# A change to a kernel

A Trainium2 kernel in raw Bass for eight cores. Each change is traced through the code before it is run; then its result is given, and at the end why.

## The reference

~~~python
import jax, jax.numpy as jnp
from jax import lax
import numpy as np
D_MODEL = 2048
BATCH = 4
SEQ = 8192
DEPTH = 1
DEC_BATCH = 1
DEC_SEQ = 16384
PAST_LEN = 128
GRID_W = 64
NA_KH = 8
NA_KW = 16
H_A = 16
DH_A = 64
D_A = H_A * DH_A
H_B = 16
DH_B = 64
D_B = H_B * DH_B
CHUNK = 128
D_MIX = D_A + D_B
D_IN_MIX = 3 * D_A + 2 * D_B
D_FF = 5632
EPS = 1e-6
kernel_name = "hymba_natten_gmlp_macaron_encoder"
def rmsnorm(x, g):
    x32 = x.astype(jnp.float32)
    y = x32 * lax.rsqrt(jnp.mean(x32 * x32, axis=-1, keepdims=True) + EPS)
    return (y * g.astype(jnp.float32)).astype(x.dtype)
def swiglu(h, w_in, w_out):
    gate, up = jnp.split(h @ w_in, 2, axis=-1)
    return (jax.nn.silu(gate) * up) @ w_out
def neighbourhood_attention(q, k, v, rpb):
    b, t, h, dh = q.shape
    rows = t // GRID_W
    kh = min(NA_KH, rows)
    qg = q.reshape(b, rows, GRID_W, h, dh)
    kg = k.reshape(b, rows, GRID_W, h, dh)
    vg = v.reshape(b, rows, GRID_W, h, dh)
    r = jnp.arange(rows)
    row_start = jnp.clip(r - kh // 2, 0, rows - kh)
    key_rows = row_start[:, None] + jnp.arange(kh)[None, :]
    k_blk = jnp.take(kg, key_rows, axis=1)
    v_blk = jnp.take(vg, key_rows, axis=1)
    c = jnp.arange(GRID_W)
    col_start = jnp.clip(c - NA_KW // 2, 0, GRID_W - NA_KW)
    col_off = c[None, :] - c[:, None]
    col_valid = (c[None, :] >= col_start[:, None]) & (c[None, :] < col_start[:, None] + NA_KW)
    row_off = key_rows - r[:, None]
    ri = (row_off + NA_KH - 1)[:, None, :, None]
    ci = (jnp.clip(col_off, -(NA_KW - 1), NA_KW - 1) + NA_KW - 1)[None, :, None, :]
    bias = rpb[:, ri, ci].astype(jnp.float32)
    bias = jnp.where(col_valid[None, :, None, :], bias, -jnp.inf)
    scale = dh ** -0.5
    s = jnp.einsum('brqhd,brkwhd->bhrqkw', qg, k_blk).astype(jnp.float32) * scale + bias
    p = jax.nn.softmax(s.reshape(b, h, rows, GRID_W, kh * GRID_W), axis=-1)
    p = p.reshape(b, h, rows, GRID_W, kh, GRID_W).astype(v.dtype)
    o = jnp.einsum('bhrqkw,brkwhd->brqhd', p, v_blk)
    return o.reshape(b, t, h * dh)
def spatial_gating(u, g, gate_norm, w_s, b_s):
    b, t, _ = u.shape
    g = rmsnorm(g, gate_norm)
    gc = g.reshape(b, t // CHUNK, CHUNK, H_B, DH_B)
    mixed = jnp.einsum('hpq,bcqhd->bcphd', w_s, gc) + b_s.T[None, None, :, :, None]
    return u * mixed.reshape(b, t, D_B)
def encoder_layer(x, ffn1_norm, ffn1_w_in, ffn1_w_out, mix_norm, w_in_mix, q_norm, k_norm,
                  attn_rpb, gate_norm, w_spatial, b_spatial, out_norm_a, out_norm_b, w_out_mix,
                  ffn2_norm, ffn2_w_in, ffn2_w_out, final_norm):
    b, t, _ = x.shape
    x = x + 0.5 * swiglu(rmsnorm(x, ffn1_norm), ffn1_w_in, ffn1_w_out)
    h = rmsnorm(x, mix_norm)
    z = h @ w_in_mix
    q, k, v, u, g = jnp.split(z, [D_A, 2 * D_A, 3 * D_A, 3 * D_A + D_B], axis=-1)
    q = rmsnorm(q.reshape(b, t, H_A, DH_A), q_norm)
    k = rmsnorm(k.reshape(b, t, H_A, DH_A), k_norm)
    v = v.reshape(b, t, H_A, DH_A)
    a = neighbourhood_attention(q, k, v, attn_rpb)
    sg = spatial_gating(jax.nn.gelu(u, approximate=False), jax.nn.gelu(g, approximate=False),
                        gate_norm, w_spatial, b_spatial)
    o = jnp.concatenate([rmsnorm(a, out_norm_a), rmsnorm(sg, out_norm_b)], axis=-1) @ w_out_mix
    x = x + o
    x = x + 0.5 * swiglu(rmsnorm(x, ffn2_norm), ffn2_w_in, ffn2_w_out)
    return rmsnorm(x, final_norm)
def setup_inputs(seed: int = 0) -> dict:
    key = jax.random.key(seed)
    ks = jax.random.split(key, 22)
    f32 = jnp.float32
    def nrm(k, shape, scale):
        return jax.random.normal(k, shape, f32) * scale
    def gain(k, shape):
        return 1.0 + 0.05 * jax.random.normal(k, shape, f32)
    return {
        "x_prompt": nrm(ks[0], (BATCH, SEQ, D_MODEL), 1.0),
        "x_sample": nrm(ks[1], (DEC_BATCH, DEC_SEQ, D_MODEL), 1.0),
        "ffn1_norm": gain(ks[2], (DEPTH, D_MODEL)),
        "ffn1_w_in": nrm(ks[3], (DEPTH, D_MODEL, 2 * D_FF), D_MODEL ** -0.5),
        "ffn1_w_out": nrm(ks[4], (DEPTH, D_FF, D_MODEL), D_FF ** -0.5),
        "mix_norm": gain(ks[5], (DEPTH, D_MODEL)),
        "w_in_mix": nrm(ks[6], (DEPTH, D_MODEL, D_IN_MIX), D_MODEL ** -0.5),
        "q_norm": gain(ks[7], (DEPTH, DH_A)),
        "k_norm": gain(ks[8], (DEPTH, DH_A)),
        "attn_rpb": nrm(ks[9], (DEPTH, H_A, 2 * NA_KH - 1, 2 * NA_KW - 1), 0.1),
        "gate_norm": gain(ks[10], (DEPTH, D_B)),
        "w_spatial": nrm(ks[11], (DEPTH, H_B, CHUNK, CHUNK), CHUNK ** -0.5),
        "b_spatial": gain(ks[12], (DEPTH, H_B, CHUNK)),
        "out_norm_a": gain(ks[13], (DEPTH, D_A)),
        "out_norm_b": gain(ks[14], (DEPTH, D_B)),
        "w_out_mix": nrm(ks[15], (DEPTH, D_MIX, D_MODEL), D_MIX ** -0.5),
        "ffn2_norm": gain(ks[16], (DEPTH, D_MODEL)),
        "ffn2_w_in": nrm(ks[17], (DEPTH, D_MODEL, 2 * D_FF), D_MODEL ** -0.5),
        "ffn2_w_out": nrm(ks[18], (DEPTH, D_FF, D_MODEL), D_FF ** -0.5),
        "final_norm": gain(ks[19], (DEPTH, D_MODEL)),
    }
def reference(x_prompt, x_sample, ffn1_norm, ffn1_w_in, ffn1_w_out, mix_norm, w_in_mix, q_norm,
              k_norm, attn_rpb, gate_norm, w_spatial, b_spatial, out_norm_a, out_norm_b, w_out_mix,
              ffn2_norm, ffn2_w_in, ffn2_w_out, final_norm):
    def run(x):
        for l in range(DEPTH):
            x = encoder_layer(x, ffn1_norm[l], ffn1_w_in[l], ffn1_w_out[l], mix_norm[l], w_in_mix[l],
                              q_norm[l], k_norm[l], attn_rpb[l], gate_norm[l], w_spatial[l],
                              b_spatial[l], out_norm_a[l], out_norm_b[l], w_out_mix[l],
                              ffn2_norm[l], ffn2_w_in[l], ffn2_w_out[l], final_norm[l])
        return x
    y_prompt = run(x_prompt)
    y_sample = run(x_sample)
    return (y_prompt, y_sample)
~~~

## The kernel

This version passes the check below. Parts that the changes do not touch are left out, as marked.

~~~python
import numpy as np
import concourse.bass as bass
import concourse.mybir as mybir
from concourse.bass_utils import run_bass_kernel_spmd
F32 = mybir.dt.float32
BF16 = mybir.dt.bfloat16
AF = mybir.ActivationFunctionType
ALU = mybir.AluOpType
D = 2048
C = 16
DFF = 5632
HC = 44
T = 512
HT = 448
NEG = -30000.0
EPS = 1e-6
# ... lines 17 to 24 left out
class Res:
    __slots__ = ("w", "r", "name")
    def __init__(self, name=""):
        self.w = None
        self.r = {}
        self.name = name
class Sched:
    NDMA = 24
# ... lines 33 to 51 left out
    def _new_sem(self, e):
        self.semgen[e] += 1
        self.sem[e] = self.nc.alloc_semaphore(f"s_{e}_{self.semgen[e]}")
# ... lines 55 to 78 left out
    def op(self, e, fn, reads=(), writes=()):
        self._deps(e, reads, writes)
        inst = fn(self.eng[e])
        if self.cnt[e] >= self.SEM_MAX:
            self._new_sem(e)
        self.cnt[e] += 1
        inst.then_inc(self.sem[e], 1)
        tok = Tok(e, self.sem[e], self.cnt[e], (e, self.semgen[e]))
        for r in reads:
            r.r[e] = tok
        for w in writes:
            w.w = tok
            w.r = {}
        self.last[e] = tok
        self.n_inst += 1
        return tok
    def dma(self, q, out, in_, reads=(), writes=(), after=None):
        self._deps(q, reads, writes)
        if after is not None:
            self._wait(q, after)
        lo, hi = (0, 8) if q == "sp" else (8, self.NDMA)
        i = self.dma_rr_q.get(q, lo)
        self.dma_rr_q[q] = lo + (i + 1 - lo) % (hi - lo)
        key = ("dma", i)
        if self.dma_cnt[i] > 0:
            self._wait(q, Tok("dma", self.dma_sems[i], self.dma_cnt[i] * 16, key))
        inst = self.eng[q].dma_start(out=out, in_=in_)
        self.dma_cnt[i] += 1
        inst.then_inc(self.dma_sems[i], 16)
        tok = Tok("dma", self.dma_sems[i], self.dma_cnt[i] * 16, key)
        for r in reads:
            r.r[key] = tok
        for w in writes:
            w.w = tok
            w.r = {}
        self.n_inst += 1
        return tok
    def all_tokens(self):
        toks = list(self.last.values())
        for i in range(self.NDMA):
            if self.dma_cnt[i] > 0:
                toks.append(Tok("dma", self.dma_sems[i], self.dma_cnt[i] * 16, ("dma", i)))
# ... lines 121 to 128 left out
    def finish(self):
        toks = self.all_tokens()
        for t in toks:
            if t.kind != "sp":
                self._wait("sp", t)
def build_program(NT, tops, bots):
    nc = bass.Bass("TRN2", target_bir_lowering=False)
    S = Sched(nc)
    NTOK_EXT = NT * T + 512
    def dram_in(name, shape, dt=F32):
        return nc.dram_tensor(name, list(shape), dt, kind="ExternalInput").ap()
    def dram_scr(name, shape, dt):
        return nc.dram_tensor(name, list(shape), dt, kind="Internal").ap()
    xin = dram_in("xin", [NT, 128, C * T])
    xh = dram_in("xh", [128, C * HT])
    w1i = dram_in("w1i", [HC, 128, 4096])
    w1o = dram_in("w1o", [16, 128, 5632])
    wfm = dram_in("wfm", [24, 128, 2048])
    wtm = dram_in("wtm", [4, 128, 8192])
    wmo = dram_in("wmo", [16, 128, 2048])
    w2i = dram_in("w2i", [HC, 128, 4096])
    w2o = dram_in("w2o", [16, 128, 5632])
# ... lines 151 to 157 stand in the diff
    y = nc.dram_tensor("y", [NT, 128, C * T], F32, kind="ExternalOutput").ap()
    win_s = [dram_scr(f"win_s{f}", [HC, 128, 4096], BF16) for f in range(2)]
    wout_s = [dram_scr(f"wout_s{f}", [16, 128, 5632], BF16) for f in range(2)]
    wfm_s = dram_scr("wfm_s", [24, 128, 2048], BF16)
    wtm_s = dram_scr("wtm_s", [4, 128, 8192], BF16)
    wmo_s = dram_scr("wmo_s", [16, 128, 2048], BF16)
    tbl_s = dram_scr("tbl_s", [16, 128, 1600], BF16)
    x1_s = dram_scr("x1_s", [NT, 128, C * T], F32)
    q_s = dram_scr("q_s", [NT, 128, 16, T], BF16)
    sg_s = dram_scr("sg_s", [NT, 128, 8 * T], BF16)
# ... lines 168 to 177 left out
    sg_res = [Res() for _ in range(NT)]
# ... lines 179 to 182 left out
    def view(ar, off, dt, shape):
        n = 1
        for s_ in shape:
            n *= s_
        if dt == F32:
            ap = ar[:, off // 4: off // 4 + n]
        else:
            ap = ar[:, off // 4: off // 4 + n // 2].bitcast(BF16)
        if len(shape) == 2:
            ap = ap.rearrange("p (a b) -> p a b", a=shape[0], b=shape[1])
        elif len(shape) == 3:
            ap = ap.rearrange("p (a b c) -> p a b c", a=shape[0], b=shape[1], c=shape[2])
        return ap
# ... lines 196 to 199 left out
    def ps_get(pool="all"):
        lst = PS_POOLS[pool]
        b = lst[ps_rr[pool] % len(lst)]
        ps_rr[pool] += 1
        return psum[b], ps_res[b]
# ... lines 205 to 208 left out
    HIDA = arena("hida", 45056)
    NG = 11
    WRA = arena("wra", NG * 4096)
    MISC = arena("misc", 37 * 1024)
    def allocator(ar, size):
        off = [0]
        def alloc(dt, shape):
            n = 1
            for s_ in shape:
                n *= s_
            nb = (n * (4 if dt == F32 else 2) + 31) // 32 * 32
            ap = view(ar, off[0], dt, shape)
            off[0] += nb
            assert off[0] <= size, off[0]
            return ap
        return alloc
    calloc = allocator(CONST, 18 * 1024)
    onesf = calloc(F32, [128])
# ... lines 227 to 233 stand in the diff
    epsb = calloc(F32, [1])
    const_res = Res("const")
    X = view(XA, 0, F32, [C, T])
    X_res = [Res(f"x{c}") for c in range(C)]
    Hb = [view(HA, 0, BF16, [C, T]), view(HB, 0, BF16, [C, T])]
    Hb_res = [[Res() for c in range(C)] for _ in range(2)]
# ... lines 240 to 246 stand in the diff
    gran_res = [Res(f"ring{i}") for i in range(NG)]
    gpos = [0]
    def ring_get(nbytes):
        n = (nbytes + 4095) // 4096
        if gpos[0] + n > NG:
# ... lines 252 to 256 left out
    def ring_load(src, dst, key, n):
        ap, rs = ring_get(2 * n)
        if first[0]:
            S.dma("pool", ap, src, writes=rs)
            S.dma("sp", dst, ap, reads=rs, writes=[wr(key)])
        else:
            S.dma("sp", ap, dst, reads=[wr(key)], writes=rs)
        return ap, rs
    malloc = allocator(MISC, 37 * 1024)
    SQ = [malloc(F32, [T]) for _ in range(2)]
    SQ_res = [Res() for _ in range(2)]
    ACC = malloc(F32, [T])
    ACC_res = Res()
    RSTD = malloc(F32, [T])
    RSTD_res = Res()
    STMP = [malloc(F32, [T]) for _ in range(2)]
    STMP_res = [Res() for _ in range(2)]
    SGN = malloc(BF16, [8, T])
# ... lines 275 to 294 stand in the diff
    PT = [valloc_b(BF16, [T]) for _ in range(4)]
    PT_res = [Res() for _ in range(4)]
    RSC = valloc_b(F32, [T])
    RSC_res = Res()
    RDEN = valloc_b(F32, [T])
    RDEN_res = Res()
    A32 = valloc_b(F32, [T])
    A32_res = Res()
    ACCA = valloc_b(F32, [T])
    ACCA_res = Res()
# ... lines 305 to 307 left out
    VP = [halloc(BF16, [8, 128]) for _ in range(3)]
# ... lines 309 to 317 left out
    Xc = [X[:, c, :] for c in range(C)]
    def load_x(i):
        for g in range(4):
# ... lines 321 to 323 left out
            else:
                S.dma("pool", X[:, 4 * g:4 * g + 4, 0:HT],
                      xh[:, g * 4 * HT:(g + 1) * 4 * HT].rearrange("p (a b) -> p a b", a=4, b=HT),
                      writes=X_res[4 * g:4 * g + 4])
    load_x(0)
    S.dma("sp", gv, gv_d, writes=[const_res])
    S.dma("sp", bsT.rearrange("p a b -> p (a b)"), bsT_d, writes=[const_res])
    S.op("dve", lambda e: e.memset(onesf, 1.0), writes=[const_res])
    S.op("dve", lambda e: e.memset(epsb, EPS), writes=[const_res])
    S.op("dve", lambda e: e.memset(blockones, 0.0), writes=[const_res])
    S.op("dve", lambda e: e.memset(blockones[0:64, 0:64], 1.0), writes=[const_res])
# ... lines 335 to 350 stand in the diff
    S.dma("sp", k_s[:, :, NT * T + HT:NTOK_EXT], SGN[:, :, 0:64], reads=[SGN_res], writes=[pad_res])
    S.dma("sp", v_s[NT * T + HT:NTOK_EXT, :], SGN[0:64, 0:4, :].rearrange("p a b -> p (a b)"), reads=[SGN_res],
          writes=[pad_res])
    for i in range(NT):
        for o in range(2):
            S.dma("sp", q_s[i][64 - 64 * o:128 - 64 * o, o::2, :], SGN[64 - 64 * o:128 - 64 * o], reads=[SGN_res],
# ... lines 357 to 359 left out
    deferred = []
# ... lines 361 to 363 left out
    for m in range(16):
        deferred.append((wmo_s[m], wmo[m], ("wmo", m)))
    for j in range(HC):
        deferred.append((win_s[1][j], w2i[j], ("win", 1, j)))
    for m in range(16):
        deferred.append((wout_s[1][m], w2o[m], ("wout", 1, m)))
    conv = {"k": 0}
    def conv_step(tok):
        if conv["k"] < len(deferred):
# ... lines 373 to 387 stand in the diff
        r, rr = rstd or (RSTD, RSTD_res)
        S.op("pe", lambda e: e.matmul(ps[:, 0:w], onesf, a[:, 0:w], start=True, stop=True),
             reads=[ar, const_res], writes=[pr])
        S.op("act", lambda e: e.activation(out=r[:, 0:w], in_=ps[:, 0:w], func=AF.Ln, bias=epsb[:, 0:1],
                                           scale=1.0 / Dn),
# ... lines 393 to 418 stand in the diff
            psu, pru = ps_get()
            for kc in range(16):
                S.op("pe", lambda e, kc=kc: e.matmul(psg[:, 0:W], sv[:, 0, kc, :], H[:, kc, 0:W],
                                                     start=(kc == 0), stop=(kc == 15)),
                     reads=sres + [H_res[kc]], writes=[prg])
            for kc in range(16):
                S.op("pe", lambda e, kc=kc: e.matmul(psu[:, 0:W], sv[:, 1, kc, :], H[:, kc, 0:W],
                                                     start=(kc == 0), stop=(kc == 15)),
                     reads=sres + [H_res[kc]], writes=[pru])
            st, sr = STMP[j % 2], STMP_res[j % 2]
            if rstd is None:
                S.op("act", lambda e: e.activation(out=st[:, 0:W], in_=psg[:, 0:W], func=AF.Silu), reads=[prg], writes=[sr])
            else:
                if j == 0:
                    rstd()
                S.op("dve", lambda e: e.tensor_tensor(out=st, in0=psg, in1=RSTD, op=ALU.mult),
                     reads=[prg, RSTD_res], writes=[sr])
                S.op("act", lambda e: e.activation(out=st, in_=st, func=AF.Silu), reads=[sr], writes=[sr])
                S.op("dve", lambda e: e.tensor_tensor(out=st, in0=st, in1=RSTD, op=ALU.mult),
                     reads=[sr, RSTD_res], writes=[sr])
            tok = S.op("dve", lambda e: e.tensor_tensor(out=HID[:, j, 0:W], in0=st[:, 0:W], in1=psu[:, 0:W], op=ALU.mult),
# ... lines 440 to 446 stand in the diff
            sv = slot.rearrange("p (j col) -> p j col", j=44, col=128)
            ps, pr = ps_get("all" if side is None else "m")
            for j in range(HC):
                S.op("pe", lambda e, j=j: e.matmul(ps[:, 0:W], sv[:, j, :], HID[:, j, 0:W], start=(j == 0),
                                                   stop=(j == HC - 1)),
                     reads=sres + [seg[j // 8]], writes=[pr])
                n += 1
                if side is not None and n % every == 0:
                    next(side, None)
# ... lines 456 to 461 stand in the diff
        W = HT if halo else T
        H, H_res = Hb[i % 2], Hb_res[i % 2]
# ... lines 464 to 494 stand in the diff
                continue
            slot, sres = ring_load(wfm[idx], wfm_s[idx], ("wfm", idx), 2048)
            sv = slot.rearrange("p (kc col) -> p kc col", kc=16, col=128)
            ps, pr = ps_get()
            for kc in range(16):
                S.op("pe", lambda e, kc=kc: e.matmul(ps[:, 0:W], sv[:, kc, :], H[:, kc, 0:W],
                                                     start=(kc == 0), stop=(kc == 15)),
                     reads=sres + [H_res[kc]], writes=[pr])
# ... lines 503 to 515 stand in the diff
            for o in range(2):
                S.dma("pool", q_s[i][64 * o:64 * o + 64, o::2, :], QN[64 * o:64 * o + 64], reads=[seg[1], qz_res[i]],
                      writes=[q_res[i]])
            t0 = 256 + i * T
            S.dma("pool", k_s[:, :, t0:t0 + T], KN, reads=[seg[2]], writes=[kv_res[2 * i + 1], kv_res[2 * i + 2]])
        else:
# ... lines 522 to 553 stand in the diff
            else:
# ... lines 555 to 624 stand in the diff
    BOT = [[(3, 0, 8)], [(2, 0, 8)], [(4, 1, 8), (7, 7, 8)], [(5, 3, 8), (6, 5, 8)], [(0, 0, 2), (1, 0, 4)]]
    cnt = {"s": 0}
    def head_loads(i, h):
        edge = i in tops or i in bots
        kv = kv_res[2 * i:2 * i + 4] + [pad_res]
        c = h // 2
        if h == 0 and edge:
            S.dma("pool", WM[i % 2], wmask_d[:, i * 64:(i + 1) * 64], writes=[WM_res[i % 2]])
        if h % 2 == 0:
            S.dma("pool", KP[c % 2], k_s[:, c, i * T:i * T + 2 * T], reads=kv, writes=[KP_res[c % 2]])
# ... lines 635 to 640 left out
    def attn(i):
# ... lines 642 to 646 left out
        for h in range(16):
# ... lines 648 to 650 left out
            vp, vr = VP[h % 3], VP_res[h % 3]
# ... lines 652 to 654 left out
            for bi, bank in enumerate(banks):
                if bi == 2 and h + 2 < 16:
                    head_loads(i, h + 2)
                pss, prs = ps_get("s")
                k = cnt["s"]
                cnt["s"] += 1
                s32, sr = S32[k % 2], S32_res[k % 2]
                pt, pr = PT[k % 4], PT_res[k % 4]
# ... lines 663 to 684 left out
                def pv(offs=offs, pt=pt, pr=pr, hs=hs, vp=vp, vr=vr, bi=bi, last=bi == len(banks) - 1, c=c, o=o, po=po, qo=qo):
# ... lines 686 to 692 left out
                    if last:
                        S.op("act", lambda e: e.activation(out=RSC[qo:qo + 64, :], in_=pso[qo:qo + 64, :], func=AF.Ln),
                             reads=[pro], writes=[RSC_res])
                        S.op("act", lambda e: e.activation(out=RDEN[po:po + 64, :], in_=RSC[qo:qo + 64, :], func=AF.Exp,
                                                           scale=-1.0), reads=[RSC_res], writes=[RDEN_res])
# ... lines 698 to 700 left out
                        if o == 1:
# ... lines 702 to 707 left out
                            else:
                                sq, sqr = SQ[c % 2], SQ_res[c % 2]
# ... lines 710 to 730 left out
    def stage_b(i):
        pss = {}
# ... lines 733 to 744 left out
        def wout_evac(m):
            psa, pra, psb, prb = pss.pop(m)
            st, sr = STMP[m % 2], STMP_res[m % 2]
# ... lines 748 to 756 left out
        if i > 0:
# ... lines 758 to 765 left out
            nxt = 6
        else:
            nxt = 0
# ... lines 769 to 774 left out
        ffn_in(1, H, H_res, T, False, rstd=lambda: norm_rstd(T, D))
        if i + 1 < NT:
            S.dma("pool", SGN.rearrange("p a b -> p (a b)"), sg_s[i + 1], reads=[sg_res[i + 1]], writes=[SGN_res])
            head_loads(i + 1, 0)
            head_loads(i + 1, 1)
            gen = attn(i + 1)
            ffn_out(1, T, gen)
            for _ in gen:
# ... lines 783 to 795 stand in the diff
    head_loads(0, 1)
    for _ in attn(0):
        pass
    for i in range(NT):
        stage_b(i)
    final_rstd()
    for m in range(16):
        final_apply(NT - 1, m)
    S.finish()
# ... lines 805 to 814 stand in the diff
    for kc in range(64):
        for c in range(64):
            cs = min(max(c - 8, 0), 48)
            if cs <= kc < cs + 16:
                col = rpb[:, :, kc - c + 15]
# ... lines 820 to 828 left out
    return np.concatenate([inner.reshape(16, 128, 576), full.reshape(16, 128, 1024)], axis=2)
def window_mask(grow0, NT, seq_of_row):
    m = np.zeros((2, NT, 8, 8), np.float32)
    for i in range(NT):
        for b in range(8):
            G = grow0 + 8 * i + b
            st, ln = seq_of_row(G)
            rs = min(max(G - 4, st), st + ln - 8)
            for j in range(8):
                for a in range(2):
                    Gk = grow0 + 8 * i + 2 * j + a - 4
                    if rs <= Gk < rs + 8:
                        m[a, i, j, b] = 1.0
    full = np.repeat(m[:, None], 64, axis=1).reshape(128, NT * 64)
    return np.ascontiguousarray(full)
def fm_tiles(xt):
# ... lines 845 to 851 stand in the diff
    if grow0 - 4 >= 0:
        halo[0:256] = x_all[t0 - 256:t0]
    if grow0 + 8 * NT + 3 <= nrows_total:
# ... lines 855 to 861 stand in the diff
def prep_weights(ffn1_norm, ffn1_w_in, ffn1_w_out, mix_norm, w_in_mix, q_norm, k_norm, attn_rpb, gate_norm,
                 w_spatial, b_spatial, out_norm_a, out_norm_b, w_out_mix, ffn2_norm, ffn2_w_in, ffn2_w_out, final_norm):
    f32 = np.float32
    def fm(v, n):
        return np.asarray(v, f32).reshape(n, 128).T
    def win(w):
        return np.ascontiguousarray(np.asarray(w, f32).reshape(16, 128, 2, HC, 128).transpose(3, 1, 2, 0, 4)).reshape(HC, 128, 4096)
    def cols(w, n):
        k = w.shape[0] // 128
        m = w.shape[1] // n
        return np.ascontiguousarray(np.asarray(w, f32).reshape(k, 128, m, n).transpose(2, 1, 0, 3)).reshape(m, 128, k * n)
    gv = np.concatenate([
        fm(ffn1_norm[0], 16), fm(mix_norm[0], 16), fm(ffn2_norm[0], 16), fm(final_norm[0], 16),
        fm(out_norm_a[0], 8), fm(out_norm_b[0], 8),
        np.tile(np.asarray(q_norm[0], f32), 2)[:, None], np.tile(np.asarray(k_norm[0], f32), 2)[:, None]], axis=1)
    ggb = np.broadcast_to(np.asarray(gate_norm[0], f32), (128, 1024))
    wsT = np.asarray(w_spatial[0], f32).transpose(2, 0, 1).reshape(128, 16 * 128)
    bs = np.asarray(b_spatial[0], f32)
    bsT = np.repeat(bs.reshape(8, 2, 128), 64, axis=1).transpose(1, 0, 2).reshape(128, 8 * 128)
    wm = w_in_mix[0]
    return dict(
        w1i=win(ffn1_w_in[0]), w1o=cols(ffn1_w_out[0], 128),
        wfm=cols(np.concatenate([wm[:, 0:2048], wm[:, 3072:4096]], axis=1), 128),
        wtm=cols(np.concatenate([wm[:, 2048:3072], wm[:, 4096:5120]], axis=1), 512),
        wmo=cols(w_out_mix[0], 128), w2i=win(ffn2_w_in[0]), w2o=cols(ffn2_w_out[0], 128),
        tbl=bias_table(np.asarray(attn_rpb[0], f32)),
        gv=np.ascontiguousarray(gv, f32), ggb=np.ascontiguousarray(ggb, f32), wsT=np.ascontiguousarray(wsT),
        bsT=np.ascontiguousarray(bsT))
# ... lines 890 to 893 left out
        for st, ln in seqs:
# ... lines 895 to 903 left out
    if NT not in _PROG:
# ... lines 905 to 912 left out
def kernel(x_prompt, x_sample, **w):
# ... lines 914 to 917 left out
    consts = host_consts()
# ... lines 919 to 926 left out
~~~

## The check

Each version is built for the chip and then run in the instruction-level simulator with its race detector on. The run must end, and the outputs must be finite and agree with the reference within bounds. A version can fail by a data race, a semaphore race, a deadlock, NaN or inf, wrong values, a read of memory that it has not written, or a refusal by the build. The simulator fills memory that was never written with NaN and refuses most reads of bytes that still belong to an earlier tile.

## Change 1, to the kernel above

~~~diff
--- before.py
+++ after.py
@@ -151,7 +151,6 @@
     tbl = dram_in("tbl", [16, 128, 1600])
     gv_d = dram_in("gv", [128, 82])
     ggb_d = dram_in("ggb", [128, 1024])
-    hmask_d = dram_in("hmask", [128, 2048])
     wsT_d = dram_in("wsT", [128, 16 * 128])
     bsT_d = dram_in("bsT", [128, 8 * 128])
     wmask_d = dram_in("wmask", [128, NT * 64])
@@ -227,7 +226,7 @@
     blockones = calloc(F32, [128])
     gv = calloc(F32, [82])
     ggb2 = calloc(F32, [2048])
-    ggbE, ggbO = ggb2[:, 0:1024], ggb2[:, 1024:2048]
+    ggb = ggb2[:, 0:1024]
     wb2 = calloc(F32, [2048])
     wsT = view(wb2, 0, BF16, [16, 128])
     bsT = view(wb2, 4096, F32, [8, 128])
@@ -240,7 +239,9 @@
     XR = [[r] for r in X_res]
     HID = view(HIDA, 0, BF16, [HC, T])
     seg = [Res(f"seg{i}") for i in range(6)]
-    GU = view(HIDA, 0, BF16, [8, T])
+    MIXR = view(HIDA, 0, F32, [T])
+    EPT = view(HIDA, 2048, F32, [T])
+    ACCS = view(HIDA, 4096, F32, [T])
     QN = view(HIDA, 8192, BF16, [8, T])
     KN = view(HIDA, 16384, BF16, [8, T])
     SG = view(HIDA, 24576, F32, [8, T])
@@ -275,20 +276,18 @@
     SGN_res = Res()
     SSQ = malloc(F32, [8])
     SSQ_res = Res()
+    RT = malloc(F32, [4])
+    RT_res = Res()
     WM = [malloc(F32, [64]) for _ in range(2)]
     WM_res = [Res() for _ in range(2)]
     tail_a = malloc(F32, [4096])
     valloc_a = allocator(tail_a, 16384)
     GG = valloc_a(F32, [1024])
     GG_res = Res()
-    GNE = valloc_a(BF16, [1024])
-    GNO = valloc_a(BF16, [1024])
-    GN_res = Res()
-    JUNK, JUNK_res = GNE, GN_res
+    GN = [valloc_a(BF16, [1024]) for _ in range(2)] + [view(HIDA, 40960 + 2048 * k, BF16, [1024]) for k in range(2)]
+    GN_res = [Res(), Res(), seg[5], seg[5]]
     VTOK = [valloc_a(BF16, [8, 4, 64]) for _ in range(2)]
     VTOK_res = [Res() for _ in range(2)]
-    GTMP = STMP[0].rearrange("p (a b) -> p a b", a=4, b=128)
-    GTMP_res = STMP_res[0]
     valloc_b = allocator(tail_a, 16384)
     S32 = [valloc_b(F32, [T]) for _ in range(2)]
     S32_res = [Res() for _ in range(2)]
@@ -335,16 +334,9 @@
     S.op("dve", lambda e: e.memset(blockones[64:128, 64:128], 1.0), writes=[const_res])
     S.op("dve", lambda e: e.tensor_scalar(out=gv[:, 80:81], in0=gv[:, 80:81], scalar1=0.125, scalar2=None,
                                           op0=ALU.mult), reads=[const_res], writes=[const_res])
-    ht = HIDA[:, 0:1024]
-    hm = HIDA[:, 2048:4096]
     hw = HIDA[:, 6144:8192]
-    S.dma("sp", ht, ggb_d, writes=[seg[0]])
-    S.dma("sp", hm, hmask_d, writes=[seg[1]])
+    S.dma("sp", ggb, ggb_d, writes=[const_res])
     S.dma("sp", hw, wsT_d, writes=[seg[3]])
-    S.op("dve", lambda e: e.tensor_tensor(out=ggbE, in0=ht, in1=hm[:, 0:1024], op=ALU.mult),
-         reads=[seg[0], seg[1]], writes=[const_res])
-    S.op("dve", lambda e: e.tensor_tensor(out=ggbO, in0=ht, in1=hm[:, 1024:2048], op=ALU.mult),
-         reads=[seg[0], seg[1]], writes=[const_res])
     S.op("dve", lambda e: e.tensor_copy(out=wsT.rearrange("p a b -> p (a b)"), in_=hw),
          reads=[seg[3]], writes=[const_res])
     S.op("dve", lambda e: e.memset(SGN, 0.0), writes=[SGN_res])
@@ -373,15 +365,16 @@
             dst, src, key = deferred[conv["k"]]
             conv["k"] += 1
             S.dma("pool", dst, src, writes=[wr(key)], after=tok)
-    def norm_stat(c, x_ap, xr):
+    def norm_stat(c, x_ap, xr, acc=None):
         w = x_ap.shape[-1]
+        a, ar = acc or (ACC, ACC_res)
         if c == 0:
-            S.op("act", lambda e: e.activation(out=ACC[:, 0:w], in_=x_ap, func=AF.Square), reads=xr, writes=[ACC_res])
+            S.op("act", lambda e: e.activation(out=a[:, 0:w], in_=x_ap, func=AF.Square), reads=xr, writes=[ar])
         else:
             sq, sr = SQ[c % 2], SQ_res[c % 2]
             S.op("act", lambda e: e.activation(out=sq[:, 0:w], in_=x_ap, func=AF.Square), reads=xr, writes=[sr])
-            S.op("dve", lambda e: e.tensor_tensor(out=ACC[:, 0:w], in0=ACC[:, 0:w], in1=sq[:, 0:w], op=ALU.add),
-                 reads=[sr, ACC_res], writes=[ACC_res])
+            S.op("dve", lambda e: e.tensor_tensor(out=a[:, 0:w], in0=a[:, 0:w], in1=sq[:, 0:w], op=ALU.add),
+                 reads=[sr, ar], writes=[ar])
     def norm_rstd(w, Dn, acc=None, rstd=None, pool="all"):
         ps, pr = ps_get(pool)
         a, ar = acc or (ACC, ACC_res)
@@ -393,26 +386,14 @@
              reads=[pr, const_res], writes=[rr])
         S.op("act", lambda e: e.activation(out=r[:, 0:w], in_=r[:, 0:w], func=AF.Exp, scale=-0.5),
              reads=[rr], writes=[rr])
-    def norm_apply(c, x_ap, xr, gcol0, out, ores):
+    def norm_apply(c, x_ap, xr, gcol0, out, ores, rstd=None):
         w = x_ap.shape[-1]
+        rs, rr = rstd or (RSTD, RSTD_res)
         S.op("dve", lambda e: e.scalar_tensor_tensor(out=out, in0=x_ap, scalar=gv[:, gcol0 + c:gcol0 + c + 1],
-                                                     in1=RSTD[:, 0:w], op0=ALU.mult, op1=ALU.mult),
-             reads=xr + [RSTD_res, const_res], writes=ores)
-    def norm_finish(xs, xres, gcol0, outs, ores, Dn):
-        norm_rstd(xs[0].shape[-1], Dn)
-        for c in range(len(xs)):
-            norm_apply(c, xs[c], xres[c], gcol0, outs[c], ores[c])
-    def fm_norm(xs, xres, gcol0, outs, ores, Dn, stats_done=False):
-        if not stats_done:
-            for c in range(len(xs)):
-                norm_stat(c, xs[c], xres[c])
-        norm_finish(xs, xres, gcol0, outs, ores, Dn)
-    deferred_tail = []
+                                                     in1=rs[:, 0:w], op0=ALU.mult, op1=ALU.mult),
+             reads=xr + [rr, const_res], writes=ores)
     def ffn_in(f, H, H_res, W, pace, rstd=None):
         for j in range(HC):
-            if j == 4:
-                while deferred_tail:
-                    deferred_tail.pop(0)()
             slot, sres = ring_load([w1i, w2i][f][j], win_s[f][j], ("win", f, j), 4096)
             sv = slot.rearrange("p (gu kc col) -> p gu kc col", gu=2, kc=16, col=128)
             psg, prg = ps_get()
@@ -440,7 +421,7 @@
                        reads=[sr, pru], writes=[seg[j // 8]])
             if pace and j % 5 == 4:
                 conv_step(tok)
-    def ffn_out(f, W, side=None, every=7):
+    def ffn_out(f, W, side=None, every=7, hnext=None):
         n = 0
         for m in range(16):
             slot, sres = ring_load([w1o, w2o][f][m], wout_s[f][m], ("wout", f, m), 5632)
@@ -456,6 +437,10 @@
             S.op("dve", lambda e: e.scalar_tensor_tensor(out=Xc[m][:, 0:W], in0=ps[:, 0:W], scalar=0.5,
                                                          in1=Xc[m][:, 0:W], op0=ALU.mult, op1=ALU.add),
                  reads=[pr, X_res[m]], writes=[X_res[m]])
+            if hnext is not None:
+                hn, hr = hnext
+                S.op("act", lambda e: e.activation(out=hn[:, m, 0:W], in_=Xc[m][:, 0:W], func=AF.Copy,
+                                                   scale=gv[:, 16 + m:17 + m]), reads=[X_res[m], const_res], writes=[hr[m]])
             norm_stat(m, Xc[m][:, 0:W], [X_res[m]])
     def stage_a(i):
         halo = i == NT
@@ -464,31 +449,106 @@
         HN, HN_res = Hb[(i + 1) % 2], Hb_res[(i + 1) % 2]
         WN = HT if i + 1 == NT else T
         ffn_in(0, H, H_res, W, 1 <= i < NT)
-        ffn_out(0, W)
+        ffn_out(0, W, hnext=(H, H_res))
         if not halo:
             for g in range(4):
                 S.dma("pool", x1_s[i][:, g * 4 * T:(g + 1) * 4 * T], X[:, 4 * g:4 * g + 4, :].rearrange("p a b -> p (a b)"),
                       reads=X_res[4 * g:4 * g + 4], writes=[x1_res[i][g]])
-        fm_norm([x[:, 0:W] for x in Xc], XR, 16, [H[:, c, 0:W] for c in range(C)], [[r] for r in H_res], D, stats_done=True)
-        if not halo:
             load_x(i + 1)
         nxt = [Xc[c][:, 0:WN] for c in range(C)]
+        nblk = [min(128, W - b * 128) for b in range(4)]
+        def mix_stats():
+            ps, pr = ps_get()
+            pt, ptr = ps_get()
+            S.op("pe", lambda e: e.matmul(ps[:, 0:W], onesf, ACC[:, 0:W], start=True, stop=True),
+                 reads=[ACC_res, const_res], writes=[pr])
+            for b in range(4):
+                M = nblk[b]
+                S.op("pe", lambda e, b=b, M=M: e.matmul(pt[0:M, b:b + 1], ACC[:, b * 128:b * 128 + M], onesf[:, 0:1],
+                                                        start=True, stop=True), reads=[ACC_res, const_res], writes=[ptr])
+            for M, lo, hi in ([(128, 0, 4)] if W == T else [(128, 0, 3), (nblk[3], 3, 4)]):
+                S.op("act", lambda e, M=M, lo=lo, hi=hi: e.activation(out=RT[0:M, lo:hi], in_=pt[0:M, lo:hi], func=AF.Ln,
+                                                                      bias=epsb[0:M, 0:1], scale=1.0 / D),
+                     reads=[ptr, const_res], writes=[RT_res])
+                S.op("act", lambda e, M=M, lo=lo, hi=hi: e.activation(out=RT[0:M, lo:hi], in_=RT[0:M, lo:hi], func=AF.Exp,
+                                                                      scale=-0.5), reads=[RT_res], writes=[RT_res])
+            S.op("act", lambda e: e.activation(out=MIXR[:, 0:W], in_=ps[:, 0:W], func=AF.Ln, bias=epsb[:, 0:1],
+                                               scale=1.0 / D), reads=[pr, const_res], writes=[seg[0]])
+            S.op("act", lambda e: e.activation(out=MIXR[:, 0:W], in_=MIXR[:, 0:W], func=AF.Exp, scale=-0.5),
+                 reads=[seg[0]], writes=[seg[0]])
+            S.op("dve", lambda e: e.tensor_scalar(out=EPT[:, 0:W], in0=ps[:, 0:W], scalar1=EPS / D, scalar2=EPS * EPS,
+                                                  op0=ALU.mult, op1=ALU.add), reads=[pr], writes=[seg[0]])
+        def tm_weights(a):
+            svs, srs = [], []
+            for t in range(2):
+                s, r = ring_load(wtm[a + t], wtm_s[a + t], ("wtm", a + t), 8192)
+                svs.append(s.rearrange("p (kc col) -> p kc col", kc=16, col=512))
+                srs.append(r)
+            return svs, srs
+        def tm_proj(blk, svs, srs):
+            M = nblk[blk]
+            pss = []
+            for t in range(2):
+                ps, pr = ps_get()
+                for kc in range(16):
+                    S.op("pe", lambda e, kc=kc: e.matmul(ps[0:M], H[:, kc, blk * 128:blk * 128 + M], svs[t][:, kc, :],
+                                                         start=(kc == 0), stop=(kc == 15)),
+                         reads=srs[t] + [H_res[kc]], writes=[pr])
+                pss.append((ps, pr))
+            return pss
+        def g_gate(blk, pss):
+            gn, gr = GN[blk], GN_res[blk]
+            for t in range(2):
+                ps, pr = pss[t]
+                S.op("act", lambda e: e.activation(out=GG[:, t * 512:(t + 1) * 512], in_=ps, func=AF.Gelu,
+                                                   scale=RT[:, blk:blk + 1]), reads=[pr, RT_res], writes=[GG_res])
+            S.op("act", lambda e: e.activation(out=gn, in_=GG, func=AF.Square, accum_out=SSQ[:, 0:1]),
+                 reads=[GG_res], writes=[gr, SSQ_res])
+            S.op("act", lambda e: e.activation(out=SSQ[:, 1:2], in_=SSQ[:, 0:1], func=AF.Sqrt, bias=epsb[:, 0:1],
+                                               scale=1.0 / 1024), reads=[SSQ_res, const_res], writes=[SSQ_res])
+            S.op("dve", lambda e: e.reciprocal(out=SSQ[:, 2:3], in_=SSQ[:, 1:2]), reads=[SSQ_res], writes=[SSQ_res])
+            S.op("dve", lambda e: e.scalar_tensor_tensor(out=gn, in0=GG, scalar=SSQ[:, 2:3], in1=ggb,
+                                                         op0=ALU.mult, op1=ALU.mult),
+                 reads=[GG_res, SSQ_res, const_res], writes=[gr])
+        def g_spatial(blk):
+            gn, gr = GN[blk], GN_res[blk]
+            for c4 in range(2):
+                ps, pr = ps_get()
+                for cc in range(4):
+                    c = c4 * 4 + cc
+                    for o in range(2):
+                        S.op("pe", lambda e, c=c, cc=cc, o=o: e.matmul(
+                            ps[64 * o:64 * o + 64, cc * 128:(cc + 1) * 128], gn[:, c * 128 + 64 * o:c * 128 + 64 * o + 64],
+                            wsT[:, 2 * c + o, :], start=True, stop=True), reads=[gr, const_res], writes=[pr])
+                S.op("dve", lambda e: e.tensor_tensor(out=SG[:, c4 * 4:(c4 + 1) * 4, blk * 128:(blk + 1) * 128],
+                                                      in0=ps.rearrange("p (a b) -> p a b", a=4, b=128),
+                                                      in1=bsT[:, c4 * 4:(c4 + 1) * 4, :], op=ALU.add),
+                     reads=[pr, const_res], writes=[seg[3 + c4]])
         chain = []
         def qk_chain(ps, pr, sq, sr, kd, c):
             ps2, pr2 = ps_get()
+            rs, rr = STMP[c % 2], STMP_res[c % 2]
             S.op("pe", lambda e: e.matmul(ps2[:, 0:W], blockones, sq[:, 0:W], start=True, stop=True),
                  reads=[sr, const_res], writes=[pr2])
-            S.op("act", lambda e: e.activation(out=RSTD[:, 0:W], in_=ps2[:, 0:W], func=AF.Ln, bias=epsb[:, 0:1],
-                                               scale=1.0 / 64),
-                 reads=[pr2, const_res], writes=[RSTD_res])
-            S.op("act", lambda e: e.activation(out=RSTD[:, 0:W], in_=RSTD[:, 0:W], func=AF.Exp, scale=-0.5),
-                 reads=[RSTD_res], writes=[RSTD_res])
+            S.op("dve", lambda e: e.scalar_tensor_tensor(out=rs[:, 0:W], in0=ps2[:, 0:W], scalar=1.0 / 64, in1=EPT[:, 0:W],
+                                                         op0=ALU.mult, op1=ALU.add), reads=[pr2, seg[0]], writes=[rr])
+            S.op("act", lambda e: e.activation(out=rs[:, 0:W], in_=rs[:, 0:W], func=AF.Ln), reads=[rr], writes=[rr])
+            S.op("act", lambda e: e.activation(out=rs[:, 0:W], in_=rs[:, 0:W], func=AF.Exp, scale=-0.5),
+                 reads=[rr], writes=[rr])
             dstb = QN if kd == "q" else KN
             dres = seg[1] if kd == "q" else seg[2]
             gcol = 80 if kd == "q" else 81
             S.op("dve", lambda e: e.scalar_tensor_tensor(out=dstb[:, c, 0:W], in0=ps[:, 0:W], scalar=gv[:, gcol:gcol + 1],
-                                                         in1=RSTD[:, 0:W], op0=ALU.mult, op1=ALU.mult),
-                 reads=[pr, RSTD_res, const_res], writes=[dres])
+                                                         in1=rs[:, 0:W], op0=ALU.mult, op1=ALU.mult),
+                 reads=[pr, rr, const_res], writes=[dres])
+        if not halo:
+            svs, srs = tm_weights(2)
+            pss = tm_proj(0, svs, srs)
+            mix_stats()
+            for blk in range(4):
+                g_gate(blk, pss)
+                if blk < 3:
+                    pss = tm_proj(blk + 1, svs, srs)
         for idx in range(24):
             kd, c = ("q", "k", "u")[idx // 8], idx % 8
             if halo and kd != "k":
@@ -503,13 +563,24 @@
             if kd == "u":
                 while chain:
                     qk_chain(*chain.pop(0))
-                S.op("act", lambda e: e.activation(out=GU[:, c, :], in_=ps, func=AF.Gelu), reads=[pr], writes=[seg[0]])
+                st, sr = STMP[c % 2], STMP_res[c % 2]
+                S.op("dve", lambda e: e.tensor_tensor(out=st, in0=ps, in1=MIXR, op=ALU.mult), reads=[pr, seg[0]], writes=[sr])
+                S.op("act", lambda e: e.activation(out=st, in_=st, func=AF.Gelu), reads=[sr], writes=[sr])
+                S.op("dve", lambda e: e.tensor_tensor(out=SG[:, c, :], in0=SG[:, c, :], in1=st, op=ALU.mult),
+                     reads=[sr, seg[3 + c // 4]], writes=[seg[3 + c // 4]])
+                norm_stat(c, SG[:, c, :], [seg[3 + c // 4]], (ACCS, seg[0]))
             else:
+                if halo and c == 0:
+                    mix_stats()
                 sq, sr = SQ[c % 2], SQ_res[c % 2]
                 S.op("act", lambda e: e.activation(out=sq[:, 0:W], in_=ps[:, 0:W], func=AF.Square), reads=[pr], writes=[sr])
                 if chain:
                     qk_chain(*chain.pop(0))
                 chain.append((ps, pr, sq, sr, kd, c))
+                if kd == "q" and c % 2 == 1:
+                    g_spatial(c // 2)
+            if not halo and idx >= 8:
+                norm_stat(idx - 8, nxt[idx - 8], XR[idx - 8])
         while chain:
             qk_chain(*chain.pop(0))
         if not halo:
@@ -522,32 +593,29 @@
             S.dma("pool", k_s[:, :, 0:256], KN[:, :, 0:256], reads=[seg[2]], writes=[kv_res[0]])
             S.dma("pool", k_s[:, :, NT * T + 256:NT * T + HT], KN[:, :, 256:HT], reads=[seg[2], pad_res],
                   writes=[kv_res[2 * NT + 1]])
-        def tm_weights(a):
-            svs, srs = [], []
-            for t in range(2):
-                s, r = ring_load(wtm[a + t], wtm_s[a + t], ("wtm", a + t), 8192)
-                svs.append(s.rearrange("p (kc col) -> p kc col", kc=16, col=512))
-                srs.append(r)
-            return svs, srs
         svs, srs = tm_weights(0)
         for blk in range(4):
-            M = min(128, W - blk * 128)
+            M = nblk[blk]
             vt, vr = VTOK[blk % 2], VTOK_res[blk % 2]
+            pss = tm_proj(blk, svs, srs)
+            if not halo and blk == 0:
+                norm_rstd(WN, D)
+                norm_rstd(T, 1024, (ACCS, seg[0]), (MIXR, seg[0]))
             for t in range(2):
-                ps, pr = ps_get()
-                for kc in range(16):
-                    S.op("pe", lambda e, kc=kc: e.matmul(ps[0:M], H[:, kc, blk * 128:blk * 128 + M], svs[t][:, kc, :],
-                                                         start=(kc == 0), stop=(kc == 15)),
-                         reads=srs[t] + [H_res[kc]], writes=[pr])
+                ps, pr = pss[t]
                 vdst = vt[0:M, 4 * t:4 * t + 4, 0:4:3, :]
                 vsrc = ps[0:M].rearrange("p (a b d) -> p a b d", a=4, b=2, d=64)
                 if t == 0:
-                    S.op("act", lambda e: e.activation(out=vdst, in_=vsrc, func=AF.Copy), reads=[pr], writes=[vr])
+                    S.op("act", lambda e: e.activation(out=vdst, in_=vsrc, func=AF.Copy, scale=RT[0:M, blk:blk + 1]),
+                         reads=[pr, RT_res], writes=[vr])
                 else:
-                    S.op("dve", lambda e: e.tensor_copy(out=vdst, in_=vsrc), reads=[pr], writes=[vr])
-                if not halo:
-                    for c in (4 * blk + 2 * t, 4 * blk + 2 * t + 1):
-                        norm_stat(c, nxt[c], XR[c])
+                    S.op("dve", lambda e: e.tensor_scalar(out=vdst, in0=vsrc, scalar1=RT[0:M, blk:blk + 1], scalar2=None,
+                                                          op0=ALU.mult), reads=[pr, RT_res], writes=[vr])
+            if not halo:
+                for c in range(4 * blk, 4 * blk + 4):
+                    norm_apply(c, nxt[c], XR[c], 0, HN[:, c, 0:WN], [HN_res[c]])
+                for c in ((), (0, 1, 2), (3, 4, 5), (6, 7))[blk]:
+                    norm_apply(c, SG[:, c, :], [seg[3 + c // 4]], 72, SGN[:, c, :], [SGN_res], (MIXR, seg[0]))
             if not halo:
                 t0 = 256 + i * T + blk * 128
                 gran = 2 * i + 1 + blk // 2
@@ -555,70 +623,11 @@
                 t0 = blk * 128 if blk < 2 else NT * T + blk * 128
                 gran = 0 if blk < 2 else 2 * NT + 1
             S.dma("pool", v_s[t0:t0 + M, :], vt[0:M].rearrange("p a b d -> p (a b d)"), reads=[vr, pad_res], writes=[kv_res[gran]])
-        if halo:
+        if not halo:
+            S.dma("pool", sg_s[i], SGN.rearrange("p a b -> p (a b)"), reads=[SGN_res], writes=[sg_res[i]])
+        else:
             while conv["k"] < len(deferred):
                 conv_step(None)
-            return
-        svs, srs = tm_weights(2)
-        def g_proj(blk):
-            pss = []
-            for t in range(2):
-                ps, pr = ps_get()
-                for kc in range(16):
-                    S.op("pe", lambda e, kc=kc: e.matmul(ps, H[:, kc, blk * 128:(blk + 1) * 128], svs[t][:, kc, :],
-                                                         start=(kc == 0), stop=(kc == 15)),
-                         reads=srs[t] + [H_res[kc]], writes=[pr])
-                pss.append((ps, pr))
-            return pss
-        def g_gate(blk, pss):
-            for t in range(2):
-                ps, pr = pss[t]
-                S.op("act", lambda e: e.activation(out=GG[:, t * 512:(t + 1) * 512], in_=ps, func=AF.Gelu),
-                     reads=[pr], writes=[GG_res])
-            S.op("act", lambda e: e.activation(out=JUNK, in_=GG, func=AF.Square, accum_out=SSQ[:, 0:1]),
-                 reads=[GG_res], writes=[JUNK_res, SSQ_res])
-            S.op("act", lambda e: e.activation(out=SSQ[:, 1:2], in_=SSQ[:, 0:1], func=AF.Sqrt, bias=epsb[:, 0:1],
-                                               scale=1.0 / 1024), reads=[SSQ_res, const_res], writes=[SSQ_res])
-            S.op("dve", lambda e: e.reciprocal(out=SSQ[:, 2:3], in_=SSQ[:, 1:2]), reads=[SSQ_res], writes=[SSQ_res])
-            S.op("dve", lambda e: e.scalar_tensor_tensor(out=GNE, in0=GG, scalar=SSQ[:, 2:3], in1=ggbE,
-                                                         op0=ALU.mult, op1=ALU.mult),
-                 reads=[GG_res, SSQ_res, const_res], writes=[GN_res])
-            S.op("dve", lambda e: e.scalar_tensor_tensor(out=GNO, in0=GG, scalar=SSQ[:, 2:3], in1=ggbO,
-                                                         op0=ALU.mult, op1=ALU.mult),
-                 reads=[GG_res, SSQ_res, const_res], writes=[GN_res])
-            for c4 in range(2):
-                ps, pr = ps_get()
-                for cc in range(4):
-                    c = c4 * 4 + cc
-                    S.op("pe", lambda e, c=c, cc=cc: e.matmul(ps[:, cc * 128:(cc + 1) * 128], GNE[:, c * 128:(c + 1) * 128],
-                                                              wsT[:, 2 * c, :], start=True, stop=False),
-                         reads=[GN_res, const_res], writes=[pr])
-                    S.op("pe", lambda e, c=c, cc=cc: e.matmul(ps[:, cc * 128:(cc + 1) * 128], GNO[:, c * 128:(c + 1) * 128],
-                                                              wsT[:, 2 * c + 1, :], start=False, stop=True),
-                         reads=[GN_res, const_res], writes=[pr])
-                S.op("dve", lambda e: e.tensor_tensor(out=GTMP, in0=ps.rearrange("p (a b) -> p a b", a=4, b=128),
-                                                      in1=bsT[:, c4 * 4:(c4 + 1) * 4, :], op=ALU.add),
-                     reads=[pr, const_res], writes=[GTMP_res])
-                S.op("dve", lambda e: e.tensor_tensor(out=SG[:, c4 * 4:(c4 + 1) * 4, blk * 128:(blk + 1) * 128], in0=GTMP,
-                                                      in1=GU[:, c4 * 4:(c4 + 1) * 4, blk * 128:(blk + 1) * 128], op=ALU.mult),
-                     reads=[GTMP_res, seg[0]], writes=[seg[3], seg[4]])
-        pss_cur = g_proj(0)
-        for blk in range(4):
-            pss_next = g_proj(blk + 1) if blk < 3 else None
-            if blk == 0:
-                norm_rstd(WN, D)
-            g_gate(blk, pss_cur)
-            pss_cur = pss_next
-            for c in range(4 * blk, 4 * blk + 4):
-                norm_apply(c, nxt[c], XR[c], 0, HN[:, c, 0:WN], [HN_res[c]])
-        sg_x = [SG[:, c, :] for c in range(8)]
-        sg_r = [[seg[3]]] * 4 + [[seg[4]]] * 4
-        for c in range(8):
-            norm_stat(c, sg_x[c], sg_r[c])
-        def tail(i=i):
-            norm_finish(sg_x, sg_r, 72, [SGN[:, c, :] for c in range(8)], [[SGN_res]] * 8, 1024)
-            S.dma("pool", sg_s[i], SGN.rearrange("p a b -> p (a b)"), reads=[SGN_res], writes=[sg_res[i]])
-        deferred_tail.append(tail)
     H, H_res = Hb[0], Hb_res[0]
     INNER = [[(3, 0, 8)], [(4, 1, 8), (7, 7, 8)], [(5, 3, 8), (6, 5, 8)], [(2, 0, 6), (0, 0, 2)], [(1, 0, 4)]]
     TOP = [[(3, 0, 8)], [(4, 0, 8)], [(5, 0, 8)], [(2, 0, 6), (0, 0, 2)], [(1, 0, 4), (6, 5, 8), (7, 7, 8)]]
@@ -783,13 +792,15 @@
                 pass
         else:
             ffn_out(1, T)
-    Hc = [H[:, c, :] for c in range(C)]
-    HR = [[r] for r in H_res]
-    fm_norm(Xc, XR, 0, Hc, HR, D)
+    for c in range(C):
+        norm_stat(c, Xc[c], XR[c])
+    norm_rstd(T, D)
+    for c in range(C):
+        norm_apply(c, Xc[c], XR[c], 0, H[:, c, :], [H_res[c]])
     for i in range(NT + 1):
         stage_a(i)
         first[0] = False
-    assert not deferred_tail and conv["k"] == len(deferred)
+    assert conv["k"] == len(deferred)
     S.barrier()
     S.dma("pool", SGN.rearrange("p a b -> p (a b)"), sg_s[0], reads=[sg_res[0]], writes=[SGN_res])
     head_loads(0, 0)
@@ -805,10 +816,7 @@
     build_program.stats = (S.n_inst, S.n_wait)
     return nc
 def host_consts():
-    f = np.arange(1024)
-    even = ((f // 64) % 2 == 0).astype(np.float32)
-    hmask = np.concatenate([np.broadcast_to(even, (128, 1024)), np.broadcast_to(1.0 - even, (128, 1024))], axis=1)
-    return np.ascontiguousarray(hmask)
+    return None
 def bias_table(rpb):
     inner = np.full((16, 2, 64, 9, 64), NEG, np.float32)
     full = np.full((16, 2, 64, 16, 64), NEG, np.float32)
@@ -845,7 +853,6 @@
     n = xt.shape[0] // T
     return np.ascontiguousarray(xt.reshape(n, T, C, 128).transpose(0, 3, 2, 1)).reshape(n, 128, C * T)
 def make_core_inputs(x_all, NT, grow0, seq_of_row, nrows_total, wts, consts):
-    hmask = consts
     t0 = grow0 * 64
     own = x_all[t0:t0 + NT * T]
     halo = np.zeros((HT, D), np.float32)
@@ -855,7 +862,7 @@
         halo[256:HT] = x_all[t0 + NT * T:t0 + NT * T + HT - 256]
     d = dict(wts)
     d.update(xin=fm_tiles(own), xh=np.ascontiguousarray(halo.reshape(HT, C, 128).transpose(2, 1, 0)).reshape(128, C * HT),
-             hmask=hmask, wmask=window_mask(grow0, NT, seq_of_row))
+             wmask=window_mask(grow0, NT, seq_of_row))
     return d
 def unpack_y(yt, NT):
     return yt.reshape(NT, 128, C, T).transpose(0, 3, 2, 1).reshape(NT * T, D)
~~~

### Trace

1. Hunks in order:
- `hmask_d` goes; `ggbE/ggbO` become one `ggb`.
- `GU` goes; `MIXR`, `EPT`, `ACCS` are placed in `HIDA` bytes 0 to 6143 (`seg[0]`).
- `RT` is added; `GNE/GNO/JUNK` become four `GN`, two of them in `HIDA` from byte 40960 (`seg[5]`); `GTMP` goes.
- The setup drops the mask products and loads `ggb` directly.
- `norm_stat`, `norm_apply` take an accumulator or rstd argument; `deferred_tail` goes.
- `ffn_out` gains `hnext`, writing gain-scaled, unnormalised x into `H`.
- `stage_a`: `load_x` moves earlier; `mix_stats`, `tm_proj`, new `g_gate` and `g_spatial` appear; `qk_chain` uses `STMP` and `EPT`.
- The idx loop multiplies u into `SG` and interleaves `norm_stat(idx - 8, ...)`.
- The V loop scales by `RT`, and applies the next norm and the SG norm. The old gate code goes. The host drops the mask.

2. Space. `MISC` in bytes: SQ 4096, ACC 2048, RSTD 2048, STMP 4096, SGN 8192, SSQ 32, RT 32, WM 512, tail 16384: 37440 of 37888. Inside the tail, GG 4096 + two GN 4096 + VTOK 8192 = 16384. The last `GN` view ends at 43008 + 2048 = 45056, exactly the size of `HIDA`. This fits.

3. Overlays in `HIDA`. Each segment is 8 x 1024 = 8192 bytes. QN is seg 1, KN seg 2, SG runs 24576 to 40959 (seg 3 for c 0..3, seg 4 for c 4..7), and GN[2], GN[3] lie in seg 5. The writes name these resources, so they order behind the PE reads in `ffn_out`. `MIXR`, `EPT`, `ACCS` are disjoint and share `seg[0]`, which only over-orders. Closed.

4. Algebra of the delayed norm. With z = H·W unnormalised and r the rstd, q normalised is z / sqrt(mean z² + EPS/r²), and EPS/r² = EPS·ss/D + EPS². `EPT` has `scalar1=EPS / D, scalar2=EPS * EPS`. Correct. V and G rows scale by `RT`, u columns by `MIXR`. The hnext gain `gv[:, 16 + m:17 + m]` is the mix norm. Correct.

5. `mix_stats` in PSUM. Four one-column matmuls into `pt`, each `start=True, stop=True`. Does a later start destroy an earlier column? The Trainium skill's PSUM page says the start flag clears has-written bits and not data, and none of these accumulates. For W = 448, `nblk` = 128, 128, 128, 64, and the reads are `[0:128, 0:3]` and `[0:64, 3:4]`, all written. In the halo stage the call comes at k, c = 0, before the first `qk_chain` reads `EPT`. Closed.

6. `g_spatial`. Outputs at partitions 64·o with 64 columns of stationary operand: o = 0 fills quadrants 0 and 1, o = 1 fills 2 and 3, each 128-column piece its own group. `wsT[:, 2 * c + o, :]` matches head 2c+o. It runs after q with c = 1, 3, 5, 7 for blk 0..3, so SG is complete before u starts. All four `GN` were made earlier by `g_gate`. Closed.

7. PSUM bank lifetime in q. At c = 1 the pending `ps` is bank n; `g_spatial` takes n+1, n+2; c = 2 takes n+3; the chain takes n+4. The pool lists are left out; a pool of all eight banks would not wrap here.

8. `SQ` lifetime in the idx loop. `sq, sr = SQ[c % 2]` is filled with the square of the projection and put in `chain`; the matmul that reads it is issued one iteration later by `qk_chain(*chain.pop(0))`. Now `if not halo and idx >= 8: norm_stat(idx - 8, nxt[idx - 8], XR[idx - 8])` comes after the append. `norm_stat` also uses `SQ[c % 2]`, with its c = idx - 8, which for k equals the loop's c. Is the pending square overwritten?
- idx 8: c = 0; `norm_stat(0)` writes only `ACC`. SQ[0] survives.
- idx 9: c = 1; SQ[1] = k². Chain entry 0 pops and reads SQ[0]. Entry 1 is appended. `norm_stat(1)` then writes `SQ[1]` with the square of nxt[1].
- idx 10: SQ[0] = k² for c = 2; entry 1 pops and its matmul with `blockones` reads SQ[1], which holds the next tile's x². Then `norm_stat(2)` overwrites SQ[0].
- idx 15: c = 7 is overwritten too and drained at idx 16.
So for every full tile, k chunks 1 to 7 (heads 2 to 15) are normalised by the wrong squares.

9. Is that a race? Both writes are on ACT and name `sr`, and the PE read names `sr` with the latest writer's token. The accesses are ordered; only the contents are wrong. The q phase (idx < 8) has no interleaved `norm_stat`, and the halo stage skips it.

10. Size of the error on ordinary tiles. nxt is raw x, with mean square near 1 over 64 features, while the true mean z² is about the mean square of the tile's x1. K comes out with a wrong scale of the order of ten or twenty percent that varies per token. Finite, and enough to disturb the attention.

11. Last own tile, i = NT - 1. `load_x(i + 1)` fetches `xh` and WN = 448. On the first core, `grow0 - 4 >= 0` is false, so `halo[0:256]` stays at the zeros of `np.zeros((HT, D))`. Hence SQ[:, 0:256] becomes 0 for c = 1..7. `qk_chain` gives `rs` = 0/64 + EPT, about 1e-6 times the mean square of x1, so rs^-0.5 is near 900 to 1000. K of those 256 real tokens is roughly 900 times too large. On the core at the far end, columns 256 to 447 suffer likewise.

12. Consequence in attention. q carries the 0.125 factor (`gv[:, 80:81]`), so correct scores have standard deviation near 1, and these near 900. Fp32 exp overflows above about 88. The lines from score to `PT` (663 to 684) are left out. No row-maximum buffer appears in the printed allocations, and the denominator is inverted by `AF.Ln` then `AF.Exp` with `scale=-1.0`. With plain exp, `PT` holds inf, the denominator is inf, its reciprocal 0, and inf times 0 is NaN. Were a maximum subtracted in unseen lines, the values would be finite and wrong.

13. True halo tokens that are zero: z = 0, EPT = 1e-12, and the factor 1e6 times 0 gives 0. No NaN arises there. The fault comes only from pairing zero squares with real z.

14. The V loop. `norm_rstd(WN, D)` writes `RSTD`, which `qk_chain` no longer uses. `norm_rstd(T, 1024, (ACCS, seg[0]), (MIXR, seg[0]))` follows the last u use of `MIXR`. SG chunks 0..7 go to `SGN` over blk 1..3, and the DMA follows. In the u phase, `norm_stat(c)` on SG and `norm_stat(8 + c)` on nxt share SQ[c % 2], but each consumes it at once. Closed.

15. Ring. `tm_weights(2)` takes eight of eleven granules and no other load occurs before its last `tm_proj`. Waits name only earlier instructions, so no cycle shows. Activation Copy with a `[P,1]` scale agrees with the Trainium skill's ScalarE page, which allows pointer scale operands.

16. Weighing. The overwritten `SQ` is certain on every schedule and corrupts most K heads. On ordinary tiles alone it would be wrong values. At cores with a zero halo it inflates real keys by about 900, and exp without a visible maximum shift overflows. The forecast is a non-finite output, with finite wrong values as the nearest alternative.

Verdict before the run: it produces NaN or inf (chance of passing: 3 in 100).

### Result

The version produced NaN or inf.

~~~text
NonfiniteError: dt.float32@misc_set+5776:[[9472, 128], [1, 512]]_acted has 461 nonfinite elements, 0.70343017578125%
~~~

## Trying a fix

Step 8 found it. Counting `MISC` in floats puts element 5776 at the start of `S32[1]`: the 461 nonfinite elements are likely exponentials of scores inflated as in step 11. The interleaved `norm_stat` must use `SQ[c % 2]` before the projection's square claims it.

~~~diff
--- before.py
+++ after.py
@@ -561,4 +561,6 @@
                                                      start=(kc == 0), stop=(kc == 15)),
                      reads=sres + [H_res[kc]], writes=[pr])
+            if not halo and idx >= 8:
+                norm_stat(idx - 8, nxt[idx - 8], XR[idx - 8])
             if kd == "u":
                 while chain:
@@ -580,6 +582,4 @@
                 if kd == "q" and c % 2 == 1:
                     g_spatial(c // 2)
-            if not halo and idx >= 8:
-                norm_stat(idx - 8, nxt[idx - 8], XR[idx - 8])
         while chain:
             qk_chain(*chain.pop(0))
~~~

At k chunk c the pending square lies in `SQ[(c - 1) % 2]`, so `norm_stat` takes the free buffer and consumes it before the new square is written. At idx 16 the pending chunk is in SQ[1] and `norm_stat(8)` uses SQ[0]. All sixteen statistics still precede `norm_rstd`, and no space or PSUM bank is added. The remaining risk is a second fault in the delayed norm or in attention, which the first one hid; passing is likely. Chance of passing: 88 in 100.

The patched version passed the check.

The pass confirms that the early rewrite of `SQ` was the fault; the patched version was not run on a chip. The patch cures it, and the statistics stay interleaved. Reading the failing activation as score exponentials rested on left-out lines. "must use `SQ[c % 2]` before the projection's square" is too strong: `norm_stat` could also take the other buffer once `qk_chain` has popped its entry.

## Why change 1 failed

The rule comes from the code: a buffer must not be rewritten before its deferred reader is issued. Resource tracking orders the writers but keeps no contents. Before the change, the next tile's `norm_stat` calls stood in the V loop, after the drain of `chain`, so no square was pending.

The address alone also fits the second half of `GG`, but `g_gate` fills that before K is made and the repair does not touch its inputs, so the scores are the better reading. A chip would compute the same wrong K in every full tile (not run).

The trace in hindsight. Step 8 decided it; steps 11 and 12 gave the likely overflow.

Step 3 is false in "Each segment is 8 x 1024 = 8192 bytes": `seg[5]` covers only j = 40 to 43, 4096 bytes, which the two `GN` views fill exactly. Nothing rests on it.

Step 7 is false: "`g_spatial` takes n+1, n+2; c = 2 takes n+3; the chain takes n+4". At c = 1 the pending `qk_chain` takes n+1 first, so `g_spatial` takes n+2 and n+3, c = 2 takes n+4 and its chain n+5. Its bank pool is left out.

Step 11 is a little low in "roughly 900 times too large": z rms over the square root of `EPT` is about 1000. Step 12's "near 900" and step 16's "about 900" inherit this.

Step 12 rested on left-out score lines; the nonfinite activation supports a plain exp without a sufficient shift. Its further path, inf times 0 to NaN, is not shown by the message.

To carry over. When statistics are interleaved into a loop that defers the reader of a rotating scratch buffer by one trip, list every writer of each slot between the fill and the deferred read; resource tracking orders the overwrite but does not prevent it.
